# A change to a kernel

A Trainium2 kernel in raw Bass. Each change is traced through the code before it is run; then its result is given, and at the end why.

## The inputs

From the reference program:

~~~python
D_MODEL = 2048
BATCH = 1
SEQ = 128
DEPTH = 2
DEC_BATCH = 1
DEC_SEQ = 128
PAST_LEN = 128
GRID_W = 64
ROPE_THETA = 10000.0
Q_BLOCK = 128
EPS = 1e-6
HEAD_DIM = 128
N_EVEN = (DEPTH + 1) // 2
N_ODD = DEPTH // 2
DA_HEADS = 8
DA_SUB = HEAD_DIM // 2
GQ_HEADS = 8
GQ_KV_HEADS = 2
GQ_REP = GQ_HEADS // GQ_KV_HEADS
ML_HEADS = 8
ML_DK = 128
ML_DV = 128
ML_CHUNK = 64
ML_CONV = 3
MLA_HEADS = 8
MLA_Q_RANK = 512
MLA_KV_RANK = 256
MLA_NOPE = 128
MLA_ROPE = 64
MLA_V = 128
D_FF = 5632
FFN_CONV = 3
EVEN_WIDTHS = (DA_HEADS * HEAD_DIM, DA_HEADS * HEAD_DIM, DA_HEADS * HEAD_DIM,
               GQ_HEADS * HEAD_DIM, GQ_KV_HEADS * HEAD_DIM, GQ_KV_HEADS * HEAD_DIM)
ODD_WIDTHS = (ML_HEADS * ML_DK, ML_HEADS * ML_DK, ML_HEADS * ML_DV, ML_HEADS * ML_DV,
              4 * ML_HEADS, MLA_Q_RANK, MLA_KV_RANK, MLA_ROPE)
EVEN_IN = sum(EVEN_WIDTHS)
ODD_IN = sum(ODD_WIDTHS)
EVEN_MIX = DA_HEADS * HEAD_DIM + GQ_HEADS * HEAD_DIM
~~~

The reference program's inputs, by name, type and shape:

~~~text
x_prompt: float32 [1, 128, 2048]
x_sample: float32 [1, 128, 2048]
cache_da_k: float32 [1, 1, 8, 2, 128, 64]
cache_da_v: float32 [1, 1, 8, 128, 128]
cache_gq_k: float32 [1, 1, 2, 128, 128]
cache_gq_v: float32 [1, 1, 2, 128, 128]
cache_mla_ckv: float32 [1, 1, 128, 256]
cache_mla_kpe: float32 [1, 1, 128, 64]
state_ml_C: float32 [1, 1, 2, 8, 128, 128]
state_ml_n: float32 [1, 1, 2, 8, 128]
state_ml_m: float32 [1, 1, 2, 8]
c: float32 [1, 2048]
c_ctx: float32 [2048]
norm1_g: float32 [2, 2048]
norm2_g: float32 [2, 2048]
w_mod: float32 [2, 2048, 12288]
b_mod: float32 [2, 12288]
even_w_in: float32 [1, 2048, 4608]
even_w_out: float32 [1, 2048, 2048]
da_lambda: float32 [1, 4, 64]
da_subln_g: float32 [1, 128]
gq_q_norm_g: float32 [1, 128]
gq_k_norm_g: float32 [1, 128]
odd_w_in: float32 [1, 2048, 4960]
odd_w_out: float32 [1, 2048, 2048]
ml_conv_w: float32 [1, 3, 2048]
ml_conv_b: float32 [1, 2048]
ml_gate_b: float32 [1, 32]
ml_norm_g: float32 [1, 128]
mla_q_norm_g: float32 [1, 512]
mla_w_uq: float32 [1, 512, 1536]
mla_kv_norm_g: float32 [1, 256]
mla_w_ukv: float32 [1, 256, 2048]
ffn_w_up: float32 [2, 2048, 11264]
ffn_conv_w: float32 [2, 3, 11264]
ffn_conv_b: float32 [2, 11264]
ffn_w_down: float32 [2, 5632, 2048]
final_norm_g: float32 [2048]
~~~

## The kernel

This version passes the check below. Parts that the changes do not touch are left out, as marked.

~~~python
from contextlib import ExitStack
import concourse.bass as bass
import numpy as np
from concourse import mybir
F32 = mybir.dt.float32
F32R = mybir.dt.float32r
ALU = mybir.AluOpType
ACT = mybir.ActivationFunctionType
X_AXIS = mybir.AxisListType.X
P = 128
D = 2048
KD = D // P
T = 128
NT = 2 * T
DEPTH = 2
# ... lines 16 to 19 left out
SUB = 64
Q_RANK, KV_RANK = 512, 256
NOPE = 128
D_FF = 5632
# ... lines 24 to 28 left out
RAW = 8
SPLIT = 4
CHUNKS = 2
SLABW = 512
GROUP = SLABW // P
MOD_SLABS = KD // CHUNKS
BATCH = 4
LEAD_COLUMNS = 48
MOD_GROUPS = 6 * D // SLABW
# ... lines 38 to 47 left out
def constants():
    c = np.zeros((P, NCONST), np.float32)
    c[:, C_IDENT:C_IDENT + P] = np.eye(P)
    c[:, C_ONES:C_ONES + P] = 1.0
    t = np.arange(T)
    for width, rot, cos, sin in ((SUB, C_ROT_SUB, C_COS_SUB, C_SIN_SUB), (P, C_ROT_HD, C_COS_HD, C_SIN_HD)):
        quarter = width // 4
        inv = np.float32(10000.0) ** (-np.arange(quarter, dtype=np.float32) / quarter)
        for f in range(P):
            g = f % width
            axis, half, j = g // (2 * quarter), (g // quarter) % 2, g % quarter
            pos = (t // GRID_W if axis == 0 else t % GRID_W).astype(np.float32)
            angle = pos * inv[j]
            c[f, cos:cos + T] = np.cos(angle)
            c[f, sin:sin + T] = np.sin(angle)
# ... lines 63 to 66 left out
    c[:, C_MASK:C_MASK + T] = np.where(t[:, None] <= t[None, :], 0.0, MASKED)
    c[:, C_MASK + T:C_MASK + 2 * T] = np.where(t[:, None] >= t[None, :], 0.0, MASKED)
    for direction in range(2):
        for kind in range(2):
# ... lines 71 to 76 left out
PARAMS = (
    ("b_mod", DEPTH * 6 * KD), ("norm1_g", DEPTH * KD), ("norm2_g", DEPTH * KD), ("final_norm_g", KD),
    ("ffn_conv_w", DEPTH * 3 * 2 * KF), ("ffn_conv_b", DEPTH * 2 * KF), ("ml_conv_w", 3 * 2 * HEADS),
    ("ml_conv_b", 2 * HEADS), ("c_ctx", KD), ("c", KD), ("da_subln_g", 1), ("gq_q_norm_g", 1),
    ("gq_k_norm_g", 1), ("ml_norm_g", 1), ("mla_q_norm_g", Q_RANK // P), ("mla_kv_norm_g", KV_RANK // P),
)
ODD_TAIL = ((4 * D // 2, 416), (4 * D // 2 + 416, 448))
PCOL = {}
_at = 0
for _name, _rows in PARAMS:
    PCOL[_name] = _at
    _at += _rows
NPAR = _at
def slabs_of(w, starts, width=SLABW):
    rows = w.reshape(-1, CHUNKS, P, w.shape[1]).transpose(0, 2, 1, 3)
    return np.ascontiguousarray(np.stack([rows[:, :, :, n:n + width] for n in starts]))
def laid_out(given):
    def features_first(a):
        return np.ascontiguousarray(np.moveaxis(a, -1, 0))
    out = {"constants": constants()}
    out["params"] = np.ascontiguousarray(np.concatenate([given[n].reshape(-1, P) for n, _ in PARAMS]).T)
    tokens = np.concatenate([given["x_prompt"][0], given["x_sample"][0]])
    out["x"] = np.ascontiguousarray(tokens.T.reshape(KD, P, NT).transpose(1, 0, 2))
    out["da_lambda"] = given["da_lambda"]
    da_k = given["cache_da_k"][0, 0].transpose(1, 3, 0, 2).reshape(P, HEADS, T)
    gq_k = features_first(given["cache_gq_k"][0, 0]).reshape(P, KV_HEADS, T)
    out["k_cache"] = np.ascontiguousarray(np.concatenate([da_k, gq_k], axis=1))
    values = np.concatenate([given["cache_da_v"][0, 0], given["cache_gq_v"][0, 0]])
    out["v_cache"] = np.ascontiguousarray(values.transpose(1, 0, 2))
    out["ckv_cache"] = np.ascontiguousarray(given["cache_mla_ckv"][0, 0].T.reshape(2, P, T).transpose(1, 0, 2))
    out["kpe_cache"] = np.ascontiguousarray(given["cache_mla_kpe"][0, 0].T)
    state = np.concatenate([given["state_ml_C"][0, 0], given["state_ml_n"][0, 0][..., None]], axis=-1)
# ... lines 109 to 115 stand in the diff
    for n, (n0, width) in enumerate(ODD_TAIL):
        out[f"odd_w_tail{n}"] = slabs_of(given["odd_w_in"][0], [n0], width)[0]
    out["odd_w_out"] = slabs_of(given["odd_w_out"][0], range(0, D, SLABW))
    ups = [n + half for n in range(0, D_FF, SLABW) for half in (0, D_FF)]
    for l in range(DEPTH):
        out[f"ffn_w_up{l}"] = slabs_of(given["ffn_w_up"][l], ups)
        out[f"ffn_w_down{l}"] = slabs_of(given["ffn_w_down"][l], range(0, D, SLABW))
    out["mla_w_uq"] = slabs_of(given["mla_w_uq"][0], range(0, 4 * 384, 384), 384)
    out["mla_w_ukv"] = slabs_of(given["mla_w_ukv"][0], range(0, D, SLABW))
    return out
class Tally:
    def __init__(self, sem):
        self.sem, self.base = sem, 0
    def at(self, n):
# ... lines 130 to 135 left out
class Phase:
    def __init__(self, load, iters, groups, per_group, mods=0, iter0=0, by_halves=True, one_bank=False, after_one_bank=False):
        self.load, self.iters, self.groups, self.per_group, self.mods, self.iter0 = \
            load, iters, groups, per_group, mods, iter0
        self.one_bank, self.after_one_bank = one_bank, after_one_bank
        own = [("own", g, k) for g in range(groups) for k in range(per_group)]
        mod = [("mod", g, k) for g in range(mods) for k in range(MOD_SLABS)]
        self.paired = bool(own and mod)
        self.seq = [] if self.paired else own + mod
        for n in range(0, len(own) if self.paired else 0, BATCH):
            self.seq += own[n:n + BATCH] + mod[n:n + BATCH]
        self.slabs = len(self.seq)
        self.own_at = [s for s, slab in enumerate(self.seq) if slab[0] == "own"]
        self.mod_at = [s for s, slab in enumerate(self.seq) if slab[0] == "mod"]
        self.ends = [self.seq.index(("own", g, per_group - 1)) for g in range(groups)]
        self.mod_ends = [self.seq.index(("mod", j, MOD_SLABS - 1)) for j in range(mods)]
# ... lines 152 to 158 stand in the diff
    def mod_slab(self, i, m):
        return (self.mod0 + i * self.mods) * MOD_SLABS + m
    def used(self, i, s):
        if self.seq[s][0] == "own":
            return "own", self.own(i, self.own_at.index(s)) + 1
        return "mod", self.mod_slab(i, self.mod_at.index(s)) + 1
    def group(self, i, g):
        return self.group0 + i * self.groups + g
    def half(self, i, g):
        return self.half0 + i * self.groups + g
    def mod_group(self, i, j):
        return self.mod0 + i * self.mods + j
    def loads_of(self, slot):
        return (self.slabs - slot + RAW - 1) // RAW if self.slabs > slot else 0
    def mod_bank(self, j):
        return MOD_BANK if self.one_bank else MOD_BANK + j % 2
    def first_bank(self, g):
# ... lines 176 to 197 stand in the diff
        return
    body(0, True, False)
    if iters > 2:
        with eng.Fori(1, iters - 1) as i:
            body(i, False, False)
    body(iters - 1, False, True)
def over(ap, n):
    return ap.unsqueeze(len(ap.shape)).broadcast_to([*ap.shape, n])
def trunk(nc, ins, outs):
    ctx = ExitStack()
    with ctx:
        def sb(name, shape, dt=F32, scope=ctx):
            return scope.enter_context(nc.sbuf_tensor(name, shape, dt))
        def tally(name):
            return Tally(ctx.enter_context(nc.semaphore(name)))
        raw = sb("raw", [P, RAW, CHUNKS, SLABW])
        w_hi = sb("w_hi", [P, SPLIT, CHUNKS, SLABW], F32R)
        w_lo = sb("w_lo", [P, SPLIT, CHUNKS, SLABW], F32R)
        x = sb("x", [P, KD, NT])
        const = sb("const", [P, NCONST])
        par = sb("par", [P, NPAR])
        mod = sb("mod", [P, DEPTH, 6 * KD, 2])
        norm_gain = sb("norm_gain", [P, DEPTH, 2, KD, 2])
        cond = sb("cond", [P, KD, QUAD])
        mod_rows = sb("mod_rows", [P, 2, SLABW])
        mod_sums = sb("mod_sums", [P, GROUP, 2])
# ... lines 224 to 233 left out
        landed = [tally(f"landed{s}") for s in range(RAW)]
# ... lines 235 to 243 left out
        paired = tally("paired")
# ... lines 245 to 274 left out
        def slab_of(w, n, k):
            if isinstance(n, int):
                return w[n, k]
            return w[bass.ds(n, 1), k].rearrange("a p c n -> p (a c) n")
        def plain(w, first, groups_per_iter):
            def load(sp, slot, i, g, k):
                return sp.dma_start(raw[:, slot], slab_of(w, i * groups_per_iter + (g + first), k))
            return load
        def half_rows(w, first):
            def load(sp, slot, i, g, k):
                return sp.dma_start(raw[:, slot], slab_of(w, g, first + k))
            return load
        def odd_tail_load(sp, slot, i, g, k):
            return sp.dma_start(raw[:, slot, :, 0:ODD_TAIL[g][1]], ins[f"odd_w_tail{g}"][k])
        def uq_load(sp, slot, i, g, k):
            return sp.dma_start(raw[:, slot, :, 0:384], ins["mla_w_uq"][g, k])
        def ukv_load(sp, slot, i, g, k):
            return sp.dma_start(raw[:, slot], ins["mla_w_ukv"][2 * g + k, 0])
        KS = KD // CHUNKS
        ph = {
            "mod": Phase(None, 4, 0, 0, mods=2),
# ... lines 296 to 303 stand in the diff
            "uq": Phase(uq_load, 1, 4, Q_RANK // (P * CHUNKS), by_halves=False),
            "ukv": Phase(ukv_load, 1, 2, 2, by_halves=False),
            ("out_a", 1): Phase(half_rows(ins["odd_w_out"], 0), 1, 4, KS // 2),
            ("out_b", 1): Phase(half_rows(ins["odd_w_out"], KS // 2), 1, 4, KS // 2),
            ("up", 1): Phase(plain(ins["ffn_w_up1"], 0, 2), 11, 2, KS),
# ... lines 309 to 323 stand in the diff
            if what == "own":
                wait(sp, hi_done.sem, count)
                wait(sp, lo_done.sem, count)
            else:
                wait(sp, mod_used.sem, count)
# ... lines 329 to 350 stand in the diff
            return landed[slot].sem, 16 * (f.slot0[slot] + i * f.loads_of(slot) + s // RAW + 1)
        def split_hi(act, f, i, o):
            q, s = f.own(i, o), f.own_at[o]
            act.wait_ge(*slab_landed(f, i, s))
            wait(act, slab_used.sem, q - SPLIT + 1)
            act.activation(w_hi[:, o % SPLIT], raw[:, s % RAW], ACT.Copy).then_inc(hi_done.sem, 1)
        def split_lo(dve, f, i, o):
            q, s = f.own(i, o), f.own_at[o]
            dve.wait_ge(hi_done.sem, q + 1)
            wait(dve, slab_used.sem, q - SPLIT + 1)
            dve.tensor_tensor(w_lo[:, o % SPLIT], raw[:, s % RAW], w_hi[:, o % SPLIT].bitcast(F32),
                              ALU.subtract).then_inc(lo_done.sem, 1)
        def split_stream(eng, f, split, places, also=None, left=(), beside=None, held=None):
            owns = len(f.own_at)
            def body(i, first, last):
                for s, (kind, g, k) in enumerate(f.seq):
                    run_pieces(f, places, i, s, first, left)
                    if kind == "mod":
                        continue
                    if beside and first:
                        beside(eng, f.own_at.index(s))
                    ahead = f.own_at.index(s) + SPLIT
                    if ahead < owns:
                        due = f, i, ahead
                    elif not last:
                        due = f, i + 1, ahead - owns
                    else:
                        due = f.next, 0, ahead - owns
                    if held is not None and last and s == f.slabs - 1:
                        held.append(lambda due=due: split(eng, *due))
                    elif due[0] is not None:
                        split(eng, *due)
                        if also:
                            also(eng, *due)
            rolled(eng, f.iters, body)
            return left_over(f, places)
        def placed(f, pieces, mod_pieces):
            return [(end + d, piece, g)
                    for ends, all_ in ((f.ends, pieces), (f.mod_ends, mod_pieces))
                    for g, end in enumerate(ends) for d, piece in enumerate(all_) if piece is not None]
        def run_pieces(f, places, i, s, first, left=()):
            if first:
                for at, call in left:
                    if at == s or (s == f.slabs - 1 and at > s):
                        call()
            for at, piece, g in places:
                if at == s:
                    piece(i, g)
                elif at == s + f.slabs and not first:
                    piece(i - 1, g)
        def left_over(f, places):
            return [(s - f.slabs, lambda piece=piece, g=g: piece(f.iters - 1, g))
                    for s in range(f.slabs, 2 * f.slabs) for at, piece, g in places if at == s]
        def product_stream(pe, f, slab_products, left, beside=None, mod_steps=()):
            also = [lambda i, j, one=one: one(pe, f, i, j) for one in mod_steps] or [None]
            places = placed(f, [], [None, *also, lambda i, j: turn_mod(pe, f, i, j)])
            def body(i, first, last):
                for s, (kind, g, k) in enumerate(f.seq):
                    if kind == "mod":
                        pe.wait_ge(*slab_landed(f, i, s))
                        mod_products(pe, f, i, s, g, k).then_inc(mod_used.sem, 1)
                    else:
                        o = f.own_at.index(s)
                        pe.wait_ge(lo_done.sem, f.own(i, o) + 1)
# ... lines 415 to 423 left out
                    if beside and first and kind == "own":
                        beside(pe, o)
            rolled(pe, f.iters, body)
            return left_over(f, places)
        def mod_products(pe, f, i, s, j, k):
            if k == 0:
                wait(pe, mod_done.sem, f.mod_group(i, j) - (0 if f.one_bank or f.after_one_bank and j == 0 else 1))
            for c in range(CHUNKS):
                n = CHUNKS * k + c
                quad = QUAD * (n % QUADS)
                mm = pe.matmul(banks[quad:quad + QUAD, f.mod_bank(j), :], cond[:, n, :], raw[:, s % RAW, c, :],
                               start=n < QUADS, stop=n >= KD - QUADS)
            return mm
        def copy_mod_rows(act, f, i, j):
            n = f.mod_group(i, j)
            act.wait_ge(mod_used.sem, f.mod_slab(i, MOD_SLABS * j + MOD_SLABS - 1) + 1)
            wait(act, rows_turned.sem, n - 1)
            act.activation(mod_rows[:, j % 2, :], banks[:, f.mod_bank(j), :], ACT.Copy).then_inc(rows_out.sem, 1)
        def turn_mod(pe, f, i, j):
            n = f.mod_group(i, j)
            if f.mod0 == 0 and isinstance(i, int) and i == 0 and j == 0:
                pe.wait_ge(tokens_in.sem, 32)
            pe.wait_ge(rows_out.sem, n + 1)
            for t in range(GROUP):
                mm = pe.transpose(banks[:, f.mod_bank(j), P * t:P * t + P], mod_rows[:, j % 2, P * t:P * t + P], ident)
# ... lines 449 to 461 stand in the diff
        def tile_region(first_bank, t, rows=P):
            return banks[0:rows, first_bank + t // 2, NT * (t % 2):NT * (t % 2) + NT]
        def three_products(pe, made, hi, lo, x_hi, x_lo, start, stop, t):
            second = t % 2 == 1
            pe.matmul(made, hi, x_hi, start=start and not second, stop=False, skip_group_check=second)
            pe.matmul(made, hi, x_lo, start=False, stop=False, skip_group_check=second)
            return pe.matmul(made, lo, x_hi, start=False, stop=stop, skip_group_check=second)
        def tile_products(pe, slot, first_bank, moving, start, stop, out, more):
            def tile_chunk(t, c):
                cols = slice(P * t, P * t + P)
                return three_products(pe, tile_region(first_bank, t), w_hi[:, slot, c, cols], w_lo[:, slot, c, cols],
                                      moving[:, c, 0:NT], moving[:, c, NT:2 * NT], start and c == 0,
                                      stop and c == CHUNKS - 1, t)
            if stop:
                for t in range(GROUP):
                    for c in range(CHUNKS):
                        mm = tile_chunk(t, c)
                    if t == GROUP // 2 - 1:
                        mm.then_inc(half_ready.sem, 1)
                return mm
            for c in range(CHUNKS):
                if c and more:
                    more(pe)
                for t in range(GROUP):
                    if c == 0 and t == GROUP // 2:
                        wait(pe, summed.sem, out)
                    mm = tile_chunk(t, c)
            return mm
        def split_products(pe, f, operand, ready, left, beside=None, mod_steps=()):
            def one(i, o, g, k, out):
                more = ready(i, o)
                return tile_products(pe, o % SPLIT, f.first_bank(g), operand(o, k), k == 0, k == f.per_group - 1, out, more)
            return product_stream(pe, f, one, left, beside, mod_steps)
        with ExitStack() as scope:
            lam_rows = sb("lam_rows", [P, 4 * SUB], scope=scope)
            lam_prod = sb("lam_prod", [P, 2 * SUB], scope=scope)
            lam_sum = sb("lam_sum", [P, 2], scope=scope)
            first = ph[order[0]]
            with nc.Block() as block:
# ... lines 501 to 507 stand in the diff
                    act.dma_start(lam_rows[:], ins["da_lambda"].rearrange("a b c -> a (b c)")
                                  .broadcast_to([P, 4 * SUB])).then_inc(lam_in.sem, 16)
                    act.dma_start(x[:], ins["x"]).then_inc(tokens_in.sem, 16)
                    act.dma_start(m0[:], ins["m0"]).then_inc(state_in.sem, 16)
                    act.dma_start(gate_b[:], ins["gate_b"]).then_inc(state_in.sem, 16)
                    act.wait_ge(small_in.sem, 16)
                    act.wait_ge(dve_step.sem, 1)
                    act.activation(cond[:, :, 0:2], par[:, PCOL["c_ctx"]:PCOL["c_ctx"] + 2 * KD]
                                   .rearrange("p (s k) -> p k s", s=2), ACT.Silu).then_inc(act_step.sem, 1)
                    act.wait_ge(dve_step.sem, 3)
                    act.activation(lam_sum[:], lam_sum[:], ACT.Exp).then_inc(act_step.sem, 1)
                @block.vector
                def _(dve):
# ... lines 521 to 537 left out
        PARTS, LEAD = KD // CHUNKS, 3
        def inverse_norm():
# ... lines 540 to 553 left out
            def on_dve(dve):
                dve.wait_ge(norm_summed.sem, norm_summed.at(1))
                dve.tensor_scalar(rt[:].unsqueeze(2), banks[:, SUM_BANK, 0:4].rearrange("p (s n) -> p s n", s=2)[:, :, 0:1],
                                  1.0 / D, EPS, ALU.mult, ALU.add).then_inc(norm_mean.sem, 1)
# ... lines 558 to 564 left out
        def squares_over(passes=1):
            for t, n in ((resid, 8 * passes), (squared, 8), (paired, 7), (folded, 8)):
                t.advance(n)
        def norm_before(l, n, xs, h, spread=0, between=None):
            gains, gain = norm_gain[:, l, n], par[:, PCOL[f"norm{n + 1}_g"] + l * KD:PCOL[f"norm{n + 1}_g"] + (l + 1) * KD]
# ... lines 570 to 575 left out
            def modulate(act, b):
                act.wait_ge(normed.sem, normed.at(b + 1))
                for k in range(*spans[b]):
                    for st in range(2):
                        tile = h[:, k, T * st:T * st + T]
                        made = act.activation(tile, tile, ACT.Identity, bias=shifts[:, k, st:st + 1],
                                              scale=gains[:, k, st:st + 1])
                made.then_inc(modulated.sem, 1)
# ... lines 584 to 633 left out
        def project(phases, operands, act_pieces, dve_pieces, moving=(None, None, None, None), products=None,
                    before=None, beside=None, start=0, mod_beside=()):
            before = before or {}
            beside = beside or {}
            def steps(n, name):
                given = [b[name] for b in (before if n == start else {}, beside.get(n, {})) if name in b]
# ... lines 640 to 670 left out
            with nc.Block() as block:
# ... lines 672 to 681 left out
                def _(act):
                    left, held = [], []
                    hold = phases[-1].next is not None and phases[-1].seq[-1][0] == "own"
                    for n, f in enumerate(phases):
# ... lines 686 to 692 left out
                        left = split_stream(act, f, split_hi, placed(f, bound(act, f, act_pieces[n]),
# ... lines 694 to 696 left out
                                            held=held if hold and f is phases[-1] else None)
# ... lines 698 to 702 left out
                def _(dve):
                    left, held = [], []
                    hold = phases[-1].next is not None and phases[-1].seq[-1][0] == "own"
                    for n, f in enumerate(phases):
# ... lines 707 to 713 left out
                        left = split_stream(dve, f, split_lo, placed(f, bound(dve, f, dve_pieces[n]),
# ... lines 715 to 717 left out
                                            held=held if hold and f is phases[-1] else None)
# ... lines 719 to 723 left out
                def _(pe):
                    left = []
                    for n, f in enumerate(phases):
# ... lines 727 to 731 left out
                        own = products and products[n]
# ... lines 733 to 753 left out
        def copy_out(dst, order=None):
# ... lines 755 to 761 left out
        def square_half(act, sq, q, n, first=0, back=0):
# ... lines 763 to 765 left out
            act.activation(sq[:, 2 * n:2 * n + 2], x[:, GROUP * q + 2 * n:GROUP * q + 2 * n + 2], ACT.Square
                           ).then_inc(squared.sem, 1)
        def fold_half(dve, sq, q, n, back=0):
# ... lines 769 to 773 left out
            dve.tensor_tensor(a, a, b, ALU.add).then_inc(paired.sem, 1)
            dve.wait_ge(paired.sem, paired.at(2 * q + n - (7 if back else 0)))
            dve.wait_ge(folded.sem, folded.at(2 * q + n - back))
            dve.tensor_tensor(sums[:], sums[:], a, ALU.add).then_inc(folded.sem, 1)
        def residual_pieces(tb, sq, gate, first=0, last=True):
            def add_half(dve, f, i, g, n):
# ... lines 780 to 783 left out
                tiles = slice(GROUP * q + 2 * n, GROUP * q + 2 * n + 2)
                two = tb[:, 2 * n:2 * n + 2].rearrange("p t (s n) -> p t s n", s=2)
                made = banks[:, f.first_bank(g) + n, :].rearrange("p (t s n) -> p t s n", t=2, s=2)
                dve.tensor_tensor(two, made, over(gate[:, tiles, :], T), ALU.mult).then_inc(summed.sem, 1)
# ... lines 788 to 800 left out
            return ([square], [add, fold]) if last else ([], [add])
        def convolution(u, y, weight, bias, count, y_free):
# ... lines 803 to 808 left out
            def middle(act, f, i, g):
                act.wait_ge(summed.sem, 2 * f.group(i, g) + 2)
                y_free(act, f, i, g)
                for t in range(GROUP):
                    mid = act.activation(y[:, g % 2, t], u[:, t], ACT.Identity, bias=bias(f, i, g, t),
                                         scale=weight(f, i, g, 1, t))
                mid.then_inc(tap[0].sem, 1)
            def neighbour(which):
                to, frm = ((1, 0), None, (0, 1))[which]
                before, after = (tap[0], tap[1]) if which == 0 else (tap[1], tap[2])
                def piece(dve, f, i, g):
                    dve.wait_ge(before.sem, before.at(count(f, i, g) + 1))
                    for t in range(GROUP):
                        yt = y[:, g % 2, t].rearrange("p (s n) -> p s n", s=2)[:, :, to:to + T - 1]
                        ut = u[:, t].rearrange("p (s n) -> p s n", s=2)[:, :, frm:frm + T - 1]
                        added = dve.scalar_tensor_tensor(yt, ut, weight(f, i, g, which, t), yt, ALU.mult, ALU.add)
                    added.then_inc(after.sem, 1)
# ... lines 826 to 832 stand in the diff
                tb = sb(f"tb{l}", [P, GROUP, NT], scope=scope)
                sq = sb(f"sq{l}", [P, GROUP, NT], scope=scope)
                u = sb(f"u{l}", [P, GROUP, NT], scope=scope)
                y = sb(f"y{l}", [P, 2, GROUP, NT], scope=scope)
                conv_col = PCOL["ffn_conv_w"] + l * 3 * 2 * KF
                bias_col = PCOL["ffn_conv_b"] + l * 2 * KF
                def column(base):
                    return lambda f, i, g, t: par[:, tiles_at(base + g * KF + t + GROUP * (i + f.iter0), 1)]
                def weight(f, i, g, which, t):
                    return column(conv_col + which * 2 * KF)(f, i, g, t)
                def y_free(act, f, i, g):
                    wait(act, act_done.sem, act_done.at(i + f.iter0))
                def silu(act, f, i, g):
                    if g == 0:
                        act.wait_ge(tap[2].sem, tap[2].at(f.group(i, g) - ups[0].group0 + 1))
                        act.activation(y[:, 0], y[:, 0], ACT.Silu).then_inc(silu_done.sem, 1)
                def multiply(dve, f, i, g):
                    if g == 1:
                        dve.wait_ge(tap[2].sem, tap[2].at(f.group(i, g) - ups[0].group0 + 1))
                        dve.wait_ge(silu_done.sem, silu_done.at(i + f.iter0 + 1))
                        dve.tensor_tensor(acts[:, tiles_at(GROUP * (i + f.iter0), GROUP), :], y[:, 0], y[:, 1], ALU.mult
                                          ).then_inc(act_done.sem, 1)
                act_pieces, dve_pieces = convolution(u, y, weight, column(bias_col),
                                                     lambda f, i, g: f.group(i, g) - ups[0].group0, y_free)
                def chunk0(s):
                    return CHUNKS * (s % down.per_group)
                def slot_of(s):
                    return slice(CHUNKS * (s % SPLIT), CHUNKS * (s % SPLIT) + CHUNKS)
                def moving_hi(act, f, i, s):
                    if s < f.per_group and isinstance(i, int) and i == 0:
                        act.wait_ge(act_done.sem, act_done.at(chunk0(s) // GROUP + 1))
                    act.activation(xs[:, slot_of(s), 0:NT], acts[:, chunk0(s):chunk0(s) + CHUNKS], ACT.Copy
                                   ).then_inc(mov_hi.sem, 1)
                def moving_lo(dve, f, i, s):
                    dve.wait_ge(mov_hi.sem, mov_hi.at(i * f.slabs + s + 1))
                    dve.tensor_tensor(xs[:, slot_of(s), NT:2 * NT], acts[:, chunk0(s):chunk0(s) + CHUNKS],
                                      xs[:, slot_of(s), 0:NT].bitcast(F32), ALU.subtract).then_inc(mov_lo.sem, 1)
                iters = sum(f.iters for f in ups)
                act_resid, dve_resid = residual_pieces(tb, sq, mod[:, l, 5 * KD:6 * KD, :])
                project([*ups, down], [lambda s, k: xs[:, CHUNKS * k:CHUNKS * k + CHUNKS]] * len(ups)
                        + [lambda s, k: xs[:, slot_of(s)]],
                        [[*act_pieces, None, None, None, silu]] * len(ups) + [act_resid],
                        [[*dve_pieces, multiply]] * len(ups) + [dve_resid],
                        moving=(down, moving_hi, moving_lo,
                                lambda pe, f, i, s: pe.wait_ge(mov_lo.sem, mov_lo.at(i * f.slabs + s + 1))),
                        before=norm_before(l, 1, xs, acts[:, 0:KD]))
                for t in tap:
                    t.advance(2 * iters)
                for t in (silu_done, act_done):
                    t.advance(iters)
                mov_hi.advance(down.iters * down.slabs)
                mov_lo.advance(down.iters * down.slabs)
# ... lines 885 to 918 left out
        def even_layer(l):
            QA, KA, VA, QB, KB, VB = 0, 8, 16, 24, 32, 34
            VA_P, VB_P, VA_S, VB_S = 0, 8, 10, 18
            SCORE_BANK, TURN_BANK, MISC_BANK = 5, 6, 7
            fm, fe, fb, fa = (ph[k] for k in ("mod", "even_in", ("out_b", 0), ("out_a", 0)))
            IN_SLABS, OUT_SLABS = len(fe.own_at), len(fb.own_at)
            with ExitStack() as scope:
# ... lines 926 to 965 left out
                misc = sorted(misc + [(unit["value"], "value", u, None) for u, unit in enumerate(units)],
                              key=lambda m: m[0])
                assert len({m[0] for m in misc}) == len(misc)
                nth = {(kind, arg): n for n, (_, kind, arg, _) in enumerate(misc)}
                GQ = 2 * 3
                def group_in(eng, g):
                    eng.wait_ge(summed.sem, 2 * fe.group(0, g) + 2)
                def misc_ended(eng, kind, arg):
                    eng.wait_ge(misc_done.sem, misc_done.at(nth[kind, arg] + 1))
# ... lines 975 to 1030 left out
                def exponentials(act, u):
# ... lines 1032 to 1036 left out
                    for r in range(unit["rows"]):
                        made = act.activation(e[:, s, keys * r:keys * r + keys], banks[:, SCORE_BANK, keys * r:keys * r + keys],
                                              ACT.Exp, bias=neg[:, s, r:r + 1], scale=scale_of(unit),
                                              accum_out=total[:, s, r:r + 1])
                    made.then_inc(exped.sem, 1)
                def diagonals(dve, u):
# ... lines 1043 to 1051 left out
                    for r in range(rows):
                        made = dve.tensor_scalar(dg[:, s, r], ident, inv[:, s, r:r + 1], None, ALU.mult)
                    made.then_inc(diag_made.sem, 1)
# ... lines 1055 to 1074 left out
                def copy_weights(act, u):
                    act.wait_ge(w_turned.sem, w_turned.at(u + 1))
                    if units[u]["da"]:
                        before = u - 6 if u - GQ >= 6 else GQ - 1
                    else:
                        before = u - 3
                    if before >= 0:
                        act.wait_ge(misc_made.sem, misc_made.at(nth["value", before] + 1))
                    out = weights_of(u)
                    act.activation(out, banks[:, TURN_BANK, 0:out.shape[1]], ACT.Copy).then_inc(w_copied.sem, 1)
                def value_products(pe, u):
# ... lines 1086 to 1090 left out
                    for m in range(w.shape[1] // P):
                        j, c = divmod(m, chunks)
                        if not unit["da"]:
                            own, cached = turned[:, (VB_P, VB_S)[stream] + unit["g"]], kv_cache[:, 1, HEADS + unit["g"]]
                        else:
                            h = 4 * unit["half"] + (2 * unit["pair"] + j if stream == 0 else unit["head"])
                            own, cached = turned[:, (VA_P, VA_S)[stream] + h], kv_cache[:, 1, h]
# ... lines 1098 to 1190 left out
                def pe_steps(pe, o):
# ... lines 1192 to 1194 left out
                    for n, (at, kind, arg, group) in enumerate(misc):
# ... lines 1196 to 1201 left out
                        made = (turn_products(pe, arg) if kind == "turn" else rms_sums(pe, arg) if kind == "sums"
                                else rms_spread(pe, *arg) if kind == "spread" else rope_products(pe, *arg) if kind == "rope"
                                else value_products(pe, arg))
                        made.then_inc(misc_made.sem, 1)
# ... lines 1206 to 1208 left out
                def act_steps(act, o):
                    for n, (at, kind, arg, _) in enumerate(misc):
                        if at + 1 == o and kind in ("turn", "value"):
                            act.wait_ge(misc_made.sem, misc_made.at(n + 1))
                            made = copy_turned(act, arg) if kind == "turn" else copy_mixed(act, arg)
                            made.then_inc(misc_done.sem, 1)
# ... lines 1215 to 1225 left out
                def dve_steps(dve, o):
# ... lines 1227 to 1233 left out
                    for n, (at, kind, arg, _) in enumerate(misc):
                        if at + 1 == o and kind in ("sums", "spread", "rope"):
                            dve.wait_ge(misc_made.sem, misc_made.at(n + 1))
                            made = (rms_mean(dve, arg) if kind == "sums" else rms_scale(dve, *arg) if kind == "spread"
                                    else rope_add(dve, *arg))
                            made.then_inc(misc_done.sem, 1)
# ... lines 1240 to 1243 left out
                def mix_ready(eng, pair):
                    eng.wait_ge(slab_used.sem, fe.own(0, IN_SLABS))
# ... lines 1246 to 1270 left out
                def mix_split(pe, g, pair):
                    if g == 0:
                        pe.wait_ge(mix_lo.sem, mix_lo.at(MIX_ORDER.index(pair) + 1))
                def on_pool(pool):
# ... lines 1275 to 1277 left out
                    pool.dma_start(kv_cache[:, 0], ins["k_cache"]).then_inc(cache_in.sem, 16)
                    pool.dma_start(kv_cache[:, 1], ins["v_cache"]).then_inc(cache_in.sem, 16)
# ... lines 1280 to 1317 left out
                project([fm, fe, fb, fa],
# ... lines 1319 to 1322 left out
                        before=dict(norm, pool=on_pool, act_first=first_squares, dve_first=first_folds), start=1,
# ... lines 1324 to 1339 left out
        NEG_M, Z, A_, EM, WG = range(5)
        def mlstm(kq, prj, sc, turned, m_end, mix):
            R = 2 * HEADS
            with ExitStack() as scope:
# ... lines 1344 to 1350 left out
                with nc.Block() as block:
                    @block.sync
                    def _(sp):
                        sp.dma_start(c0[:], ins["state"]).then_inc(small_in.sem, 16)
# ... lines 1355 to 1378 left out
                with nc.Block() as block:
# ... lines 1380 to 1411 left out
                    def _(dve):
                        for j in range(8):
                            d, n0 = j // 4, (4 * j) % R
                            dve.wait_ge(E.sem, E.at(1 + j))
                            for m in range(4):
                                made = dve.scalar_tensor_tensor(
                                    ee[:, 4 * j + m], banks[:, j, T * m:T * m + T], turned[:, 4 + d, n0 + m:n0 + m + 1],
                                    const[:, C_MASK + T * d:C_MASK + T * d + T], ALU.add, ALU.add)
                            made.then_inc(V.sem, 1)
# ... lines 1421 to 1541 left out
        def latent_and_out(l, lat, mix):
            KEYS = 3 * T
            SCORE_BANK, TURN_BANK, MISC_BANK = 5, 6, 7
# ... lines 1545 to 1547 left out
            with ExitStack() as scope:
# ... lines 1549 to 1573 left out
                nth = {(kind, arg): n for n, (_, kind, arg) in enumerate(misc)}
                def uq_products(pe, f, i, s, g, k):
# ... lines 1576 to 1580 left out
                    for c in range(CHUNKS):
                        n = CHUNKS * k + c
                        for t in range(4):
                            made = tile_region(f.first_bank(g), t, NOPE if t < 2 else SUB)
# ... lines 1585 to 1618 left out
                def misc_ended(eng, kind, arg):
                    eng.wait_ge(misc_done.sem, misc_done.at(nth[kind, arg] + 1))
# ... lines 1621 to 1646 left out
                def exponentials(act, u):
# ... lines 1648 to 1652 left out
                    for r in range(unit["rows"]):
                        made = act.activation(e[:, s, keys * r:keys * r + keys], banks[:, SCORE_BANK, keys * r:keys * r + keys],
                                              ACT.Exp, bias=neg[:, s, r:r + 1], scale=SCALE, accum_out=total[:, s, r:r + 1])
                    made.then_inc(exped.sem, 1)
                def diagonals(dve, u):
# ... lines 1658 to 1662 left out
                    for r in range(rows):
                        made = dve.tensor_scalar(dg[:, s, r], ident, inv[:, s, r:r + 1], None, ALU.mult)
                    made.then_inc(diag_made.sem, 1)
# ... lines 1666 to 1676 left out
                def copy_weights(act, u):
                    act.wait_ge(w_turned.sem, w_turned.at(u + 1))
                    if u >= 2:
                        act.wait_ge(misc_made.sem, misc_made.at(nth["value", u - 2] + 1))
# ... lines 1681 to 1735 left out
                def pe_steps(pe, o):
# ... lines 1737 to 1739 left out
                    for n, (at, kind, arg) in enumerate(misc):
                        if at == o:
                            if n:
                                pe.wait_ge(misc_done.sem, misc_done.at(n))
                            made = rope_products(pe, arg) if kind == "rope" else value_products(pe, arg)
                            made.then_inc(misc_made.sem, 1)
# ... lines 1746 to 1776 left out
                def on_sp(sp):
                    sp.dma_start(cached[:], ins["ckv_cache"]).then_inc(small_in.sem, 16)
                    sp.dma_start(kp[:, NT:KEYS], ins["kpe_cache"]).then_inc(small_in.sem, 16)
# ... lines 1780 to 1801 left out
                project([fq, fkv, fa, fb],
# ... lines 1803 to 1806 left out
                        before=dict(sp=on_sp, pool=on_pool, act=on_act, dve=on_dve),
# ... lines 1808 to 1811 left out
        def odd_layer(l):
            with ExitStack() as outer:
                mix = sb("mix1", [P, 2 * HEADS, NT], scope=outer)
                with ExitStack() as scope:
                    lat = sb("lat", [P, 7, NT], scope=scope)
                    with ExitStack() as rec:
# ... lines 1818 to 1824 left out
                        with ExitStack() as inner:
# ... lines 1826 to 1918 left out
                            def gate_exponentials(act):
# ... lines 1920 to 1922 left out
                                act.activation(ex, ex, ACT.Ln, bias=1.0).then_inc(gate_exp.sem, 1)
                            def gate_weights(act):
                                act.wait_ge(gate_step.sem, gate_step.at(10))
                                for d in range(2):
                                    act.activation(ordered(A_, d), mm_[:, d], ACT.Exp, bias=m0[:, d:d + 1], scale=-1.0)
                                    act.activation(ordered(EM, d), ms[:, d], ACT.Exp, scale=-1.0)
                                    made = act.activation(ordered(WG, d), zz[:, d], ACT.Exp, bias=n_end[:, d:d + 1])
                                made.then_inc(gate_exp.sem, 1)
# ... lines 1931 to 1955 left out
                            def gate_scans(dve):
# ... lines 1957 to 1975 left out
                                for d in range(2):
                                    dve.tensor_scalar(ordered(NEG_M, d), mm_[:, d], -1.0, None, ALU.mult)
                                    made = dve.tensor_copy(ordered(Z, d), zz[:, d])
                                made.then_inc(gate_step.sem, 1)
# ... lines 1980 to 2021 left out
                            project([ft, fq, ph["odd_vo"]],
# ... lines 2023 to 2026 left out
                                    before=norm, beside={2: beside_vo})
# ... lines 2028 to 2034 left out
        with ExitStack() as scope:
# ... lines 2036 to 2038 left out
            with nc.Block() as block:
# ... lines 2040 to 2049 left out
                def _(dve):
                    sum_dve(dve)
                    for k in range(KD):
                        st = dve.scalar_tensor_tensor(y_out[:, k], x[:, k], par[:, g0 + k:g0 + k + 1],
# ... lines 2054 to 2059 left out
INPUTS = ("x_prompt", "x_sample", "cache_da_k", "cache_da_v", "cache_gq_k", "cache_gq_v", "cache_mla_ckv",
# ... lines 2061 to 2067 left out
def returned(r):
# ... lines 2069 to 2071 left out
    made = (y[0], y[1], da_k[None, None], r["new_da_v"].transpose(1, 0, 2)[None, None],
# ... lines 2073 to 2075 left out
    return tuple(np.ascontiguousarray(a) for a in made)
def kernel(**inputs):
# ... lines 2078 to 2080 left out
    arrays, ins, outs = {}, {}, {}
    given = {name: np.ascontiguousarray(inputs[name]) for name in INPUTS}
    for name, a in laid_out(given).items():
        arrays[f"in_{name}"] = a
        ins[name] = nc.dram_tensor(f"in_{name}", a.shape, mybir.dt.from_np(a.dtype), kind="ExternalInput").ap()
    for name, shape in OUTPUTS:
        outs[name] = nc.dram_tensor(f"out_{name}", shape, F32, kind="ExternalOutput").ap()
# ... lines 2088 to 2090 left out
~~~

## The check

Each version is built for the chip and then run in the instruction-level simulator with its race detector on. The run must end, and the outputs must be finite and agree with the reference within bounds. A version can fail by a data race, a semaphore race, a deadlock, NaN or inf, wrong values, a read of memory that it has not written, or a refusal by the build. The simulator fills memory that was never written with NaN and refuses most reads of bytes that still belong to an earlier tile.

## Change 1, to the kernel above

~~~diff
--- before.py
+++ after.py
@@ -109,7 +109,7 @@
     out["state"] = np.ascontiguousarray(state.reshape(2 * HEADS, P, P + 1).transpose(1, 0, 2))
     out["m0"] = np.concatenate([np.zeros((HEADS, 2), np.float32), given["state_ml_m"][0, 0].T])
     out["gate_b"] = given["ml_gate_b"].reshape(4 * HEADS, 1)
-    out["w_mod"] = np.stack([slabs_of(w, range(0, 6 * D, SLABW)) for w in given["w_mod"]])
+    out["w_mod"] = np.concatenate([slabs_of(w, range(0, 6 * D, SLABW)) for w in given["w_mod"]])
     out["even_w_in"] = slabs_of(given["even_w_in"][0], [SLABW * g for g in EVEN_ORDER])
     out["even_w_out"] = slabs_of(given["even_w_out"][0], range(0, D, SLABW))
     out["odd_w_in"] = slabs_of(given["odd_w_in"][0], range(0, 8 * SLABW, SLABW))
@@ -152,7 +152,7 @@
         self.by_halves = by_halves
         self.own0 = self.group0 = self.mod0 = self.half0 = 0
         self.slot0 = [0] * RAW
-        self.before = [("own", 0)] * RAW
+        self.loads = {}
         self.next = None
     def own(self, i, o):
         return self.own0 + i * len(self.own_at) + o
@@ -176,22 +176,50 @@
         return 2 * ((self.group0 + g) % 2)
 def plan(phases):
     own = group = mod = half = 0
-    held, last = [0] * RAW, [("own", 0)] * RAW
+    held = [0] * RAW
     for n, ph in enumerate(phases):
         ph.own0, ph.group0, ph.mod0, ph.half0 = own, group, mod, half
-        ph.slot0, ph.before = list(held), list(last)
+        ph.slot0 = list(held)
         assert ph.iters == 1 or ph.groups % 2 == 0
         for slot in range(RAW):
-            k = ph.loads_of(slot)
-            held[slot] += k * ph.iters
-            if k:
-                last[slot] = ph.used(ph.iters - 1, slot + RAW * (k - 1))
+            held[slot] += ph.loads_of(slot) * ph.iters
         own += ph.iters * len(ph.own_at)
         group += ph.iters * ph.groups
         mod += ph.iters * ph.mods
         half += ph.iters * ph.groups if ph.by_halves else 0
         ph.next = phases[n + 1] if n + 1 < len(phases) else None
     assert mod == DEPTH * MOD_GROUPS
+def load_order(phases):
+    line = [(f, i, s) for f in phases for i in range(f.iters) for s in range(f.slabs)]
+    split_at, holds, due = [], [None] * RAW, []
+    for at, (f, i, s) in enumerate(line):
+        held = holds[s % RAW]
+        if held is None:
+            freed, after = -1, ("own", 0)
+        else:
+            kind, nth, where = held
+            if kind == "mod":
+                freed = where
+            else:
+                freed = split_at[nth - SPLIT] if nth >= SPLIT else split_at[0] - 1
+            after = kind, nth + 1
+        due.append((freed, at, f, i, s, after))
+        kind = f.seq[s][0]
+        if kind == "own":
+            holds[s % RAW] = "own", f.own(i, f.own_at.index(s)), at
+            split_at.append(at)
+        else:
+            holds[s % RAW] = "mod", f.mod_slab(i, f.mod_at.index(s)), at
+    due.sort(key=lambda load: load[:2])
+    first = [(f, i, s, after) for freed, at, f, i, s, after in due if freed < 0]
+    for freed, at, f, i, s, after in due:
+        if freed >= 0:
+            g, n, _ = line[freed]
+            g.loads.setdefault(n, []).append((f, i, s, after))
+    for f in phases:
+        made = [[(g is f, m - n if g is f else m, s) for g, m, s, _ in f.loads.get(n, [])] for n in range(f.iters)]
+        assert all(a == made[1] for a in made[2:-1])
+    return first
 def rolled(eng, iters, body):
     if iters == 1:
         body(0, True, True)
@@ -296,8 +324,7 @@
             "even_in": Phase(plain(ins["even_w_in"], 0, 9), 1, 9, KS, mods=8, one_bank=True),
             ("out_b", 0): Phase(half_rows(ins["even_w_out"], KS // 2), 1, 4, KS // 2, mods=2, one_bank=True),
             ("out_a", 0): Phase(half_rows(ins["even_w_out"], 0), 1, 4, KS // 2, mods=2, after_one_bank=True),
-            ("up", 0): Phase(plain(ins["ffn_w_up0"], 0, 2), 2, 2, KS, mods=2),
-            ("up_end", 0): Phase(plain(ins["ffn_w_up0"], 4, 2), 9, 2, KS, mods=2, iter0=2),
+            ("up", 0): Phase(plain(ins["ffn_w_up0"], 0, 2), 11, 2, KS, mods=2),
             "odd_qk": Phase(plain(ins["odd_w_in"], 0, 2), 2, 2, KS, mods=2),
             "odd_vo": Phase(plain(ins["odd_w_in"], 4, 4), 1, 4, KS, mods=2),
             "odd_tail": Phase(odd_tail_load, 1, 2, KS, by_halves=False),
@@ -309,15 +336,12 @@
         }
         for l in range(DEPTH):
             ph["down", l] = Phase(plain(ins[f"ffn_w_down{l}"], 0, 2), 2, 2, KF // CHUNKS)
-        order = ["mod", "even_in", ("out_b", 0), ("out_a", 0), ("up", 0), ("up_end", 0), ("down", 0),
+        order = ["mod", "even_in", ("out_b", 0), ("out_a", 0), ("up", 0), ("down", 0),
                  "odd_tail", "odd_qk", "odd_vo", "uq", "ukv", ("out_a", 1), ("out_b", 1), ("up", 1), ("down", 1)]
         plan([ph[k] for k in order])
-        def mod_columns(f, i, j):
-            l = f.mod0 // MOD_GROUPS
-            return l, GROUP * (f.mod_group(i, j) - l * MOD_GROUPS)
+        first_loads = load_order([ph[k] for k in order])
         def mod_load(sp, f, slot, i, j, k):
-            l = f.mod0 // MOD_GROUPS
-            return sp.dma_start(raw[:, slot], slab_of(ins["w_mod"][l], f.mod_group(i, j) - l * MOD_GROUPS, k))
+            return sp.dma_start(raw[:, slot], slab_of(ins["w_mod"], f.mod_group(i, j), k))
         def load_slab(sp, f, i, s, in_slot_before):
             slot = s % RAW
             what, count = in_slot_before
@@ -329,22 +353,21 @@
             kind, g, k = f.seq[s]
             dma = f.load(sp, slot, i, g, k) if kind == "own" else mod_load(sp, f, slot, i, g, k)
             dma.then_inc(landed[slot].sem, 16)
-        def sp_first(sp, f):
-            if f is not None:
-                for s in range(min(RAW, f.slabs)):
-                    load_slab(sp, f, 0, s, f.before[s])
+        def held_before(f, i, s):
+            if s >= RAW:
+                return f.used(i, s - RAW)
+            return f.used(i - 1, s + RAW * (f.loads_of(s) - 1))
+        def sp_first(sp):
+            for f, i, s, after in first_loads:
+                load_slab(sp, f, i, s, after)
         def sp_stream(sp, f):
-            def earlier(s):
-                return s - RAW + 0.5 if f.paired and f.seq[s % f.slabs][0] == "own" and s + BATCH < 2 * f.mods * MOD_SLABS else s
             def body(i, first, last):
-                for s in sorted(range(RAW, f.slabs if last else f.slabs + RAW), key=earlier):
-                    if s < f.slabs:
-                        load_slab(sp, f, i, s, f.used(i, s - RAW))
+                n = 0 if first else f.iters - 1 if last else 1
+                for g, m, s, after in f.loads.get(n, []):
+                    if g is f and not first and not last:
+                        load_slab(sp, f, i + (m - n), s, held_before(f, i + (m - n), s))
                     else:
-                        newest = s - f.slabs + RAW * (f.loads_of(s - f.slabs) - 1)
-                        load_slab(sp, f, i + 1, s - f.slabs, f.used(i, newest))
-                if last:
-                    sp_first(sp, f.next)
+                        load_slab(sp, g, m, s, after)
             rolled(sp, f.iters, body)
         def slab_landed(f, i, s):
             slot = s % RAW
@@ -449,13 +472,14 @@
             mm.then_inc(rows_turned.sem, 1)
         def add_mod_bias(dve, f, i, j):
             dve.wait_ge(rows_turned.sem, f.mod_group(i, j) + 1)
-            l, tile = mod_columns(f, i, j)
-            bias = par[:, PCOL["b_mod"] + l * 6 * KD:PCOL["b_mod"] + (l + 1) * 6 * KD]
+            tile = GROUP * f.mod_group(i, j)
+            bias = par[:, PCOL["b_mod"]:PCOL["b_mod"] + DEPTH * 6 * KD]
+            columns = mod.rearrange("p l t c -> p (l t) c")
             quads = banks[:, f.mod_bank(j), :].rearrange("p (t q s) -> p t s q", t=GROUP, q=QUADS)
             wait(dve, mod_done.sem, f.mod_group(i, j))
             dve.tensor_reduce(mod_sums[:], quads[:, :, 0:2], X_AXIS, ALU.add).then_inc(mod_summed.sem, 1)
             dve.wait_ge(mod_summed.sem, f.mod_group(i, j) + 1)
-            dve.tensor_tensor(mod[:, l, tiles_at(tile, GROUP), :], mod_sums[:],
+            dve.tensor_tensor(columns[:, tiles_at(tile, GROUP), :], mod_sums[:],
                               over(bias[:, tiles_at(tile, GROUP)], 2), ALU.add).then_inc(mod_done.sem, 1)
         def tiles_at(n, k):
             return slice(n, n + k) if isinstance(n, int) else bass.ds(n, k)
@@ -501,7 +525,7 @@
                 @block.sync
                 def _(sp):
                     sp.dma_start(par[:], ins["params"]).then_inc(small_in.sem, 16)
-                    sp_first(sp, first)
+                    sp_first(sp)
                 @block.scalar
                 def _(act):
                     act.dma_start(const[:], ins["constants"]).then_inc(tokens_in.sem, 16)
@@ -826,7 +850,7 @@
                 return piece
             return [take, None, middle], [None, None, None, neighbour(0), None, neighbour(2)]
         def ffn(l):
-            ups, down = [ph[k, l] for k in ("up", "up_end") if (k, l) in ph], ph["down", l]
+            ups, down = [ph["up", l]], ph["down", l]
             with ExitStack() as scope:
                 acts = sb(f"acts{l}", [P, KF, NT], scope=scope)
                 xs = sb(f"xs_ffn{l}", [P, KD, 2 * NT], F32R, scope)
~~~

### Trace

**Step 1. The hunks.**
- `w_mod`: `np.stack` becomes `np.concatenate`, so [2,24,8,128,2,512] becomes [48,8,128,2,512].
- `Phase`: `before` is replaced by `loads`.
- `plan` loses `last`. The new `load_order` simulates holders of the 8 `raw` slots and sorts the loads.
- `ph`: `up`,0 (2 iterations) and `up_end`,0 (9) become one 11-iteration phase with mods=2.
- `mod_columns` goes, and `mod_load` indexes `w_mod` by global group.
- `sp_first` and `sp_stream` are rebuilt. `held_before` is new. `hi_done`, `lo_done`, `mod_used` and `landed[slot]` are involved.
- `add_mod_bias` uses a flat view of `mod` and the whole `b_mod`.
- The first block calls `sp_first(sp)`. `ffn` uses `ups = [ph["up", l]]`.

**Step 2. Flat modulation indices.** `MOD_GROUPS` = 6·2048/512 = 24. Mods: 4·2 + 8 + 2 + 2 = 20 before `up`,0; 11·2 = 22 gives 42; `odd_qk` 4 and `odd_vo` 2 give 48, so `assert mod == DEPTH * MOD_GROUPS` holds. In `up`,0 the groups run 20 to 41 and cross layers at i=2. Group 24 gives tile 96 = 6·KD, which in `(l t)` is l=1, t=0. `b_mod` is first in PARAMS, 192 columns with layer outermost, so bias column 96 is the same element. At i=10, j=1 the group is 41, tiles 164 to 167, inside 192. Shapes: `columns[:, 4 tiles, :]` is [128,4,2], as are `mod_sums` and `over(bias, 2)`. Both merged dims are contiguous inside a partition, so no later dim steps a partition, the hazard the Trainium skill's SBUF page names. The DVE operands are all SBUF. `w[bass.ds(n,1),k]` has four dims, [1,128,2,512], which matches "a p c n".

**Step 3. Merged phase.** Each iteration has 2·8 = 16 own and 16 mod slabs, sequence 32, groups even as `plan` asserts. `plain(w,0,2)` yields groups 0 to 21 of 22. The former `iter0=2` is covered by i itself: activation tiles start at 4·i, and at i=10 are 40 to 43 of 44. `iters = sum(...)` is still 11, so the `tap`, `silu_done` and `act_done` advances hold. Pieces overrunning an iteration go through `piece(i - 1, g)`. Does anything need a layer-0 group from the second half of `up`? Groups 20 to 23, the gate at 5·KD, are still made in i=0 and 1, and `down`,0 is their reader. Closed.

**Step 4. First loads and the first join.** Line positions 0 to 63 are the mod phase. Positions 0 to 7 find `holds` None, freed -1, and form `first`, waiting for count 0. Position 8 is freed by mod position 0 and waits `mod_used` 1. For `even_in`, own 0..3 sit at 64..67 (freed 56..59) and mods at 68..71 (freed 60..63). Position 72 goes to slot 0, held by own 0: `split_at[0] - 1` = 63, `after` = ("own", 1). The sort gives (63,71) before (63,72), so 64..71 are issued before SP waits for `hi_done` 1. Can that wait strand SP in the mod phase? The initial splits are in lines left out, but they need only slabs 64..67, already issued. No dependence on slab 72 is printed.

**Step 5. General deadlock test.** A load into a slot last held by own n is tied to `split_at[n - SPLIT]`. `split_stream` issues the split of own n at that step (`ahead = index + SPLIT`), and `slab_used` n-3 is the matching product. Could SP wait there with a slab PE needs unissued? Every load has freed < its position, so every load with position ≤ F is sorted before those freed later than F, and ties sort by position. PE can reach F.

Is the holder itself always loaded first? The danger is an own slab replacing a mod. At `even_in`, relative 132 is own 68 in slot 4, replacing the mod at 124: freed 124. Its successor, relative 140, is freed at own 64's position, 128, later. `odd_vo` position 36 is own 20, freed 28; its successor is freed at 32. `up`,0 into `down`,0: own 4 is freed at -4, its successor at 0. Per-slot order stays line order, as `slab_landed` assumes.

**Step 6. Reordering between slots.** At the end of `even_in`, loads 136..139 (freed 120..123) precede 132..135 (freed 124..127). SP waits for the split of own 64, whose slab 128 was issued at freed 112. Mods 124..127 were issued at 116..119. Nothing before position 132 is missing, so the inversion does no harm.

**Step 7. Odd sizes.** `down` has 44 slabs, two static iterations. Iteration 1 slab 0 uses slot 0 after slab 40, own four back, freed at slab 36. Slab 4 uses slot 4 after slab 36, freed at 32. The `landed` target for slot 0 adds `loads_of(0)` = (44+7)//8 = 6; slot 4 adds 5. Both agree with the load counts. `ukv` has 4 slabs, so `out_a`,1 slab 4 follows `uq` slab 4 and is issued in `uq`, two phases ahead. The entry carries its own phase and count, and `raw` is allocated for the whole kernel. Closed.

**Step 8. Rolled middle.** In `up`,0, own loads run 16 positions ahead and mod loads 8 ahead. Trip n therefore issues own positions 16..47 and mod positions 8..39 relative to itself, the same for n = 1..9. `made` records (0 or 1, s), and the assertion holds. At i=9 the last target is iteration 10. For s=0, `held_before(f, i+1, 0)` is `used(i, 24)`, the last tenant of slot 0. For s=20 it is `used(i, 12)`, a mod. First and last bodies use absolute m, with n = 0 and 10. The mod phase's trips 1 and 2 both issue 8..15 and the next 0..7; position 63 belongs to trip 3. `up`,1 has 16 owns and a lead of 12: positions 12..27, again uniform. With 2 iterations `made[2:-1]` is empty.

**Step 9. Overwrite and shared counts.** Does an early load overwrite a slab still being read? `load_slab` waits both `hi_done` and `lo_done` at n+1, covering the ACT and DVE readers; for mods, `mod_used` is incremented by the last product of the slab. The Trainium skill's DMA page warns that two in-flight DMAs on one semaphore confuse partial counts. Here the next DMA of a slot waits for a consumer that itself waited for the full 16·n of `landed[slot]`, so only one is in flight per semaphore.

**Step 10. Block ends.** `out_a`,0 issues loads up to `up` slab 43. These wait for splits of `up` own 0..3, made at `out_a` own steps 12..15 through `f.next`. Its sequence ends with a mod, so nothing is held. Where `hold` is true, `held` is a list local to the same block function; the lines draining it are left out, yet the split cannot belong to a later block's list. Every SP wait in `load_slab` has its increment in the same block.

**Step 11. Weighing.** No fault was found. The riskiest access is the early own load into a slot across a join, such as slab 72 or `up` slab 40; the count `kind, nth + 1` and the two split waits close it. The residual risk is in unseen users of removed names and the unseen initial splits. The forecast is a pass.

Verdict before the run: it passes the check (chance of passing: 88 in 100).

### Result

The version passed the check. It also gave the right result on a Trainium2 chip.

## Why change 1 passed

A near version deadlocked:

~~~text
DeadlockException: Deadlock detected!
simulate(): machine quiescent with 5 timeline(s) still parked — deadlock:
  Core 0: PL waits for SP, SP waits for ACT, ACT waits for PL.
  The program has branches, so an instruction said to be still to come may never run.
  Core 0: PL is stuck at I-108 (EventSemaphore): barrier_Pool_Activation_PE_DVE_SP_gather (Sem96) is 3 and must be >= 4. SP I-105 (Drain, just before kernel.py:344) would add 1, but comes 9 instructions after I-62, where SP is stuck; 40 more instructions would add to it.
[cut]
~~~

From that version to this one:

~~~diff
--- before.py
+++ after.py
@@ -202,5 +202,5 @@
                 freed = where
             else:
-                freed = split_at[nth - SPLIT] if nth >= SPLIT else -1
+                freed = split_at[nth - SPLIT] if nth >= SPLIT else split_at[0] - 1
             after = kind, nth + 1
         due.append((freed, at, f, i, s, after))
~~~

The weakest place is the first tenants of `w_hi`. The first block calls `sp_first(sp)`, which issues every load with `freed < 0`, while the splits of own slabs 0 to 3 belong to the later `project` block.

The `mod` phase fills line positions 0 to 63, so own 0 to 3 stand at 64 to 67 and their slots are refilled at 72 to 75. `split_at[0] - 1` gives these four loads freed 63, the last slab of `mod`'s trip 3, inside `project([fm, fe, fb, fa]`. Only positions 0 to 7 stay in `first`, with count 0.

The near version gave -1. Position 72 then entered `first` with `("own", 1)`, and SP met `wait(sp, hi_done.sem, count)` before the first block had ended. The message fits: SP waits for ACT, ACT waits for PL, and PL is stuck at `barrier_Pool_Activation_PE_DVE_SP_gather`, which is 3 and needs SP's Drain. The printed part of the message does not name SP's semaphore; of those on which `load_slab` waits, ACT increments only `hi_done`.

The rule is that an engine must not wait, before a block's closing barrier, for an increment that stands after it. It comes from the code and the message. The passing version also gave the right result on a chip; the near version on a chip is not run.

The trace in hindsight. Step 4 decided it: `split_at[0] - 1` = 63 keeps load 72 out of `first`. It asked whether SP strands in `mod`, but did not spell out the first block's barrier, where -1 fails.

Step 10 is false in "loads up to `up` slab 43": 43 counts from the start of `out_a`,0, which has 32 slabs, so this is `up` slab 11. Step 11 repeats it with "`up` slab 40", which is slab 8. Step 2's "The DVE operands are all SBUF" holds only for the changed `tensor_tensor`; the `tensor_reduce` before it reads `banks`, which is PSUM.

Steps 4 and 10 rest on left-out lines for the initial splits and the draining of `held`; "the split cannot belong to a later block's list" is partly a guess. The pass settles both doubts for these inputs, and the unseen users of removed names as well.

To carry over. When a change computes a global load order and issues part of it in an earlier block, check that every load placed there waits only for counts reachable before that block's closing barrier, above all the loads that replace the first tenants.
